# A change to a kernel

A Trainium2 kernel in raw Bass. Each change is traced through the code before it is run; then its result is given, and at the end why.

## The inputs

From the reference program:

~~~python
D_MODEL = 1024
BATCH = 1
SEQ = 128
DEPTH = 2
DEC_BATCH = 1
DEC_SEQ = 512
PAST_LEN = 128
GRID_W = 64
N_EVEN = (DEPTH + 1) // 2
N_ODD = DEPTH // 2
EPS = 1e-6
D_A = D_MODEL // 2
A_BLOCKS = 8
A_BS = D_A // A_BLOCKS
A_CONV = 4
A_C = 8.0
D_B = D_MODEL // 2
POOL_WINDOWS = (2, 4, 8, 16)
B_GROUPS = len(POOL_WINDOWS)
B_GS = D_B // B_GROUPS
D_C = D_MODEL // 2
C_CONV = 31
HEAD_DIM = 64
N_Q_HEADS = (D_MODEL // 2) // HEAD_DIM
N_KV_HEADS = 2
D_ATT = N_Q_HEADS * HEAD_DIM
D_KV = N_KV_HEADS * HEAD_DIM
Q_BLOCK = 128
ROPE_THETA = 10000.0
D_FF = 2816
N_EXPERTS = 8
TOP_K = 2
D_FF_E = 1408
D_IN_EVEN = 2 * D_A + D_B
D_IN_ODD = 2 * D_C + D_ATT + 2 * D_KV
kernel_name = 'hybrid_diffusion_prefix_trunk_step'
~~~

The reference program's inputs, by name, type and shape:

~~~text
x_prompt: float32 [1, 128, 1024]
x_sample: float32 [1, 512, 1024]
c: float32 [1, 1024]
state_rglru: float32 [1, 1, 2, 512]
cache_k: float32 [1, 1, 128, 2, 64]
cache_v: float32 [1, 1, 128, 2, 64]
c_ctx: float32 [1024]
w_mod: float32 [2, 1024, 6144]
b_mod: float32 [2, 6144]
norm1: float32 [2, 1024]
norm2: float32 [2, 1024]
ev_w_in: float32 [1, 1024, 1536]
a_conv_w: float32 [1, 4, 512]
a_conv_b: float32 [1, 512]
a_w_r: float32 [1, 2, 8, 64, 64]
a_b_r: float32 [1, 2, 512]
a_w_i: float32 [1, 2, 8, 64, 64]
a_b_i: float32 [1, 2, 512]
a_lam: float32 [1, 2, 512]
b_w_pool: float32 [1, 4, 128, 128]
b_scale: float32 [1, 512]
ev_w_out: float32 [1, 1024, 1024]
od_w_in: float32 [1, 1024, 1792]
c_conv_w: float32 [1, 31, 512]
c_conv_b: float32 [1, 512]
c_ln_g: float32 [1, 512]
c_ln_b: float32 [1, 512]
q_norm: float32 [1, 64]
k_norm: float32 [1, 64]
od_w_out: float32 [1, 1024, 1024]
ff_w1: float32 [1, 1024, 2816]
ff_w3: float32 [1, 1024, 2816]
ff_w2: float32 [1, 2816, 1024]
moe_w_router: float32 [1, 1024, 8]
moe_b_router: float32 [1, 8]
moe_w1: float32 [1, 8, 1024, 1408]
moe_w3: float32 [1, 8, 1024, 1408]
moe_w2: float32 [1, 8, 1408, 1024]
norm_f: float32 [1024]
~~~

## The kernel

This version passes the check below. Parts that the changes do not touch are left out, as marked.

~~~python
from contextlib import ExitStack
import numpy as np
import concourse.bass as bass
from concourse import mybir
F32 = mybir.dt.float32
F32R = mybir.dt.float32r
I32 = mybir.dt.int32
U32 = mybir.dt.uint32
ALU = mybir.AluOpType
ACT = mybir.ActivationFunctionType
AX_X = mybir.AxisListType.X
AX_XY = mybir.AxisListType.XY
P = 128
D = 1024
KT = D // P
TP, TS = 128, 512
T = TP + TS
TT = T // P
TH = T // 2
# ... lines 20 to 29 left out
NE = 8
# ... lines 31 to 40 left out
HW, H0 = T + 8, 8
EIN, EOUT, FF, OIN, OOUT, MOE = 0, 6, 10, 50, 57, 61
# ... lines 43 to 61 left out
def taken_before(r):
# ... lines 63 to 65 left out
    for n in range(MOE):
# ... lines 67 to 69 left out
WHOLE = (slice(0, D), slice(D, 2 * D))
# ... lines 71 to 82 left out
IDENT, BEFORE, SWAP = range(3)
def hybrid_trunk_step(nc, a):
    ctx = ExitStack()
    with ctx:
        def sem(name):
            return ctx.enter_context(nc.semaphore(name))
        here = [16512]
        def place(name, shape, dt=F32, at=None):
            size = 4
            for n in shape[1:]:
                size *= n
            off = here[0] if at is None else at
            if at is None:
                here[0] += (size + 31) // 32 * 32
            return nc.alloc_sbuf_tensor_at(name, shape, dt, offset=off)
        xT = place("xT", [P, KT, T])
        at_hh, at_hl = here[0], here[0] + 4 * KT * HW
        h_wide = place("h_wide", [P, 2, KT, HW], F32R)
        h_both = h_wide[:, :, :, H0:HW]
        hh, hl = h_wide[:, 0, :, H0:HW], h_wide[:, 1, :, H0:HW]
# ... lines 103 to 108 left out
        at_spare = here[0]
        wg = place("wg", [P, 16, P])
        acc_ff = place("acc_ff", [P, 2, 2, 256], at=at_spare)
        yf = place("yf", [P, NC, HW], at=at_hh)[:, :, H0:HW]
        ii = place("ii", [P, NC, HW], at=at_hl)[:, :, H0:HW]
        mats = place("mats", [P, 3, P])
        ones = place("ones", [P, P])
# ... lines 116 to 130 left out
        iota8 = place("iota8", [P, NE])
        brow = place("brow", [P, NE])
        tok_id = place("tok_id", [P, TT])
        slots = place("slots", [P, TT, 2], I32)
        ids = place("ids", [P, NE, TT], I32)
        ids_now = place("ids_now", [P, TT], I32)
        slot_w = place("slot_w", [P, NE, TT])
# ... lines 138 to 140 left out
        scratch = here[0]
        xrows = place("xrows", [P, TT, D], at=scratch)
        prow = place("prow", [P, 3, P], at=scratch + 4 * TT * D)
        off = scratch
# ... lines 145 to 160 left out
        top = off
        g_both = place("g_both", [P, 2, JT, T], F32R, at=scratch)
        g_hi, g_lo = g_both[:, 0], g_both[:, 1]
        top = max(top, scratch + 8 * JT * T)
        off = scratch
# ... lines 166 to 196 left out
        top = max(top, off)
        pt = [place("pt0", [P, 5, TS], at=at_hh), place("pt1", [P, 5, TS], at=at_hl)]
        ptp = sin_t.rearrange("p (a c) -> p a c", a=4)
        q_wide = place("q_wide", [P, 4, TS], F32R, at=at_spare)
        q_keep = place("q_keep", [P, TS], F32R, at=at_rows)
        at_qf = scratch + 4 * NC * (656 + 688)
        q_tall = place("q_tall", [P, NC, T], F32R, at=at_qf)
        k_high = [place(f"k_high{e}", [P, T], F32R, at=at_tmp + 4 * PADW * e) for e in range(2)]
        k_low = [place("k_low0", [P, T], F32R, at=at_tmp + 8 * PADW), place("k_low1", [P, T], F32R, at=at_qf + 4 * T * (NC + 1))]
# ... lines 206 to 215 stand in the diff
        ix8 = place("ix8", [P, TT, 8], U32)
        ixf = place("ixf", [P, TT, 2])
# ... lines 218 to 231 stand in the diff
        rows_y4 = place("rows_y4", [P, 4, 4, P], at=at_spare)
        rows_y2 = place("rows_y2", [P, 2, TT, P], at=at_spare)
        yb = tmp[:, 0:4:2, :]
        rows_c = place("rows_c", [P, TT, 2, D], at=scratch)
        norm_row = place("norm_row", [P, D], at=at_hh)
        gate_cols = place("gate_cols", [P, 2, KT, P], at=at_hl)
        z_ms, z_rs = rs[:, 0:TT], rs[:, 8:8 + TT]
        W13_END = 2 * (MOE + N_ITEM * (NE - 1) + N_UP)
        h_dram = nc.dram_tensor("h_rows", (T, D), F32).ap()
        y_dram = nc.dram_tensor("y_rows", (Y_TILES, P, D), F32).ap()
        assert top <= nc.sbuf_usable_end, (top, nc.sbuf_usable_end)
        ps = ctx.enter_context(nc.psum_tensor("ps", [P, 8, 512], F32))
# ... lines 244 to 285 left out
        chain = sem("chain")
# ... lines 287 to 321 left out
        kv_stored = sem("kv_stored")
# ... lines 323 to 350 left out
        r_members = sem("r_members")
        r_ranks = sem("r_ranks")
        r_d = sem("r_d")
        r_exp = sem("r_exp")
# ... lines 355 to 362 stand in the diff
        iota_in = sem("iota_in")
        zeros_set = sem("zeros_set")
        y_zero = sem("y_zero")
        ids_copied = sem("ids_copied")
# ... lines 367 to 384 left out
        ident = mats[:, IDENT, :]
        def sil(h, width=TH):
            return tmp[:, h, 0:width]
        def gf(h, width=TH):
# ... lines 389 to 458 left out
        def _(sp):
# ... lines 460 to 580 left out
            sp.dma_start(norm_row[:, :], a["norm_f"].rearrange("(o c) -> o c", o=1).to_broadcast([P, D])).then_inc(x_in, 16)
# ... lines 582 to 587 left out
        def _(act):
            act.dma_start(mats[:, :, :], a["const_mats"].rearrange("m p c -> p m c")).then_inc(mats_in, 16)
# ... lines 590 to 617 left out
            def split_hi(c, i=0, parts=WHOLE, fine=False, which=(0, 1)):
                n, slot = c + 4 * i, ring_of(c) % 4
                for h in which:
                    act.wait_ge(slot_in[slot][h], 16 * (landed(ring_of(c)) + i))
                    if c >= 2:
                        act.wait_ge(gemm_out, 2 * (n - 2) + (h + 1 if fine else 2))
                    act.activation(hi[c % 2][:, parts[h]], raw[slot][:, parts[h]], ACT.Copy).then_inc(hi_done, 1)
# ... lines 625 to 629 left out
            def mod_row(first, count=1):
                for q in range(first, first + count):
# ... lines 632 to 634 left out
                    act.activation(mrow[:, q % 2, :], ps[0:2, mod_bank(q), 0:256], ACT.Copy).then_inc(mod_rows, 1)
# ... lines 636 to 645 left out
            for g in range(1, 10, 2):
# ... lines 647 to 649 left out
                act.activation(xT[:, 4 * q:4 * q + 4, t * P:(t + 1) * P],
                               ps[:, X_BANKS[g % 3], :].rearrange("p (k c) -> p k c", k=4), ACT.Copy).then_inc(x_kept, 1)
# ... lines 652 to 663 left out
            def shift_hi(i, layer, which):
                act.wait_ge(mod_set, i + 1)
                act.activation(sh_h, mod[:, layer, 24 * which:24 * which + KT, :], ACT.Copy).then_inc(n_shift, 1)
# ... lines 667 to 679 left out
            act.activation(wr_hi[:, :, :], wr_raw[:, :, :], ACT.Copy).then_inc(wr_h, 1)
# ... lines 681 to 695 left out
            for c in range(6):
                split_hi(EIN + c + 2)
# ... lines 698 to 731 left out
            act.activation(sm[0:8, 0:16, :].rearrange("p a b -> p (a b)"), ps[0:8, 2, 0:P], ACT.Copy).then_inc(st_kept, 1)
            for c in range(NC):
                act.wait_ge(e_y, c + 1)
                act.activation(hh[:, c, :], tmp[:, 2 + c % 2, 0:T], ACT.Copy).then_inc(e_yhi, 1)
            for c in range(3):
                split_hi(EOUT + c + 2)
# ... lines 738 to 748 left out
            split_hi(FF + 1)
            root(1)
            def ff13_evac(n, j, f):
# ... lines 752 to 758 left out
                for h in range(2):
                    act.wait_ge(f_gate, at + h + 1)
                    act.activation(g_hi[:, j, h * TH:(h + 1) * TH], gf(h), ACT.Copy).then_inc(f_hi, 1)
# ... lines 762 to 766 left out
            for f in range(2):
                n0 = FF + N_ITEM * f
                for j in range(8):
                    ff13_evac(n0 + j, j, f)
                    split_hi(n0 + j + 2)
                for j in (8, 9):
                    ff13_evac(n0 + j, j, f)
                    split_hi(n0 + j + 2, 0, PART)
                split_hi(n0 + N_UP, 0, DOWN)
                ff13_evac(n0 + JT - 1, JT - 1, f)
                split_hi(n0 + N_UP + 1, 0, DOWN)
                for m in range(KT):
                    if f and m == KT - 1:
                        norm2_hi(m)
                    split_hi(n0 + N_UP + m + 2, 0, DOWN if m < KT - 2 else WHOLE)
# ... lines 782 to 791 left out
            for p in range(7):
                split_hi(OIN + p + 2)
# ... lines 794 to 802 left out
            act.activation(vt[:, 2:6, :], ps[:, 4, 0:512].rearrange("p (a b) -> p a b", a=4), ACT.Copy).then_inc(v_kept, 1)
            for j in range(NC):
                act.wait_ge(o_rope, j + 1)
                act.activation(q_wide[HEADS[1], j, :], qf[HEADS[1], j, TP:T], ACT.Copy).then_inc(q_hi, 1)
                if j:
                    act.wait_ge(q_set, j)
                act.activation(q_keep[HEADS[0], :], qf[HEADS[0], j, TP:T], ACT.Copy).then_inc(q_hi, 1)
                act.wait_ge(q_lo, 2 * j + 2)
                act.activation(q_tall[HEADS[0], j, TP:T], q_keep[HEADS[0], :], ACT.Copy).then_inc(q_set, 1)
            act.wait_ge(o_rope, 5)
            act.wait_ge(v_kept, 2)
            for e in range(2):
                for part in (e, 1 - e):
                    act.activation(k_high[e][HEADS[part], :], kk[HEADS[e], :], ACT.Copy).then_inc(q_hi, 1)
            def kept(s):
# ... lines 818 to 821 left out
                if t == 0:
                    act.activation(ptp[:, h % 2, :], ps[:, 4, 0:P], ACT.Copy).then_inc(a_kept, 1)
                else:
                    act.activation(pt[h % 2][:, :, (t - 1) * P:t * P], ps[:, 4:6, :].rearrange("p a b -> p (a b)")[:, 0:T].rearrange("p (k c) -> p k c", k=5),
                                   ACT.Copy).then_inc(a_kept, 1)
            def normed(s):
                width = P if s % TT == 0 else T
                act.wait_ge(a_sum, s + 1)
                act.activation(pp[:, s % 2, 0:width], pp[:, s % 2, 0:width], ACT.Copy, scale=am[:, 3, s % 2:s % 2 + 1]).then_inc(a_norm, 1)
            def head_hi(h):
                act.wait_ge(a_pv, h + 1)
                r = slice(HD * (h // 4), HD * (h // 4) + HD)
                act.activation(hh[r, 4 + h % 4, 0:TP], ps[r, 7, 0:TP], ACT.Copy)
                act.activation(hh[r, 4 + h % 4, TP:T], ps[r, 6, 0:TS], ACT.Copy).then_inc(a_ohi, 1)
# ... lines 836 to 865 left out
            for c in range(NC):
# ... lines 867 to 869 left out
                elif c == 0:
# ... lines 871 to 874 left out
                act.activation(hh[:, c, :], tmp[:, c % 2, 0:T], ACT.Copy).then_inc(l_hi, 1)
            for c in range(4):
                if c < 2:
                    split_hi(OOUT + c + 2)
            squares(3, lambda k: (evac, 2 * (OOUT + k // 2 + 1)))
            root(3)
            for k in range(KT):
                act.wait_ge(n_t, k + 1)
                for lo_t, hi_t, cond in SEGS:
                    last = act.activation(hf[:, k, lo_t:hi_t], tmp[:, 2 + k % 2, lo_t:hi_t], ACT.Identity, bias=mod[:, 1, 24 + k, cond:cond + 1])
# ... lines 885 to 892 stand in the diff
                act.wait_ge(ht_turned, g + 1)
                act.activation(hrows[:, g // 2, 512 * (g % 2):512 * (g % 2) + 512], ps[:, g % 4, :], ACT.Copy).then_inc(ht_kept, 1)
# ... lines 895 to 906 stand in the diff
            def w13(e, width, halves):
                n0, more, f = MOE + N_ITEM * e, (N_ITEM // 4) * e, 2 + e
                token, early = by_token(width, halves), wide(width, halves) and not by_token(width, halves)
                sil2, gf2 = tmp[:, 0:2, 0:width], tmp[:, 2:4, 0:width]
# ... lines 911 to 930 left out
                def kept_pair(p, h=0):
                    inc = 4 // halves
                    if token:
                        act.wait_ge(gemm_out, 2 * (n0 + (2 * p + 3 if p < JP - 1 else N_UP)))
                        act.activation(g_hi[:, 2 * p:2 * p + 2, 0:P], gated_t(p % 2), ACT.Copy).then_inc(f_hi, 4)
                        return
                    act.wait_ge(evac, 2 * (n0 + 2 * p) + inc * (h + 1))
                    act.activation(g_hi[:, 2 * p:2 * p + 2, h * TH:h * TH + width], gf2, ACT.Copy).then_inc(f_hi, inc)
                def kept_odd(h=0):
                    if token:
                        act.wait_ge(gemm_out, 2 * (n0 + N_UP + 1))
                        act.activation(g_hi[:, JT - 1, 0:P], ps[:, 5, 0:P], ACT.Copy).then_inc(f_hi, 2)
                        return
                    act.wait_ge(evac, 2 * (n0 + JT - 1) + 4 // halves * (h + 1))
                    act.activation(g_hi[:, JT - 1, h * TH:h * TH + width], gf(h, width), ACT.Copy).then_inc(f_hi, 2 // halves)
                def ahead(q, which=(0, 1)):
                    parts = WHOLE if q < JT - 1 else PART if q < N_UP else DOWN_PAIR[(q - N_UP) % 2]
                    split_hi(MOE + q, more, parts, halves == 1, which)
# ... lines 949 to 984 left out
            def gather(e):
                size, before = tables(e)
                def tile(g):
                    act.wait_ge(g_turned, before + g + 1)
                    act.activation(hh[:, :, g * P:(g + 1) * P].rearrange("p (a b) c -> p a b c", a=2),
                                   turned_in(g), ACT.Copy).then_inc(g_hi_kept, 1)
                tiles_of(act, size, tile)
            def w2(e, width, halves, last):
                n0, more = MOE + N_ITEM * e + N_UP, (N_ITEM // 4) * e
                token = by_token(width, halves)
                def kept(q):
# ... lines 996 to 999 left out
                    elif q:
                        act.wait_ge(y_turned, KT * e + 2 * q)
                    for h in range(halves):
                        act.wait_ge(gemm_out, 2 * (n0 + 2 * q + 1) + 2 // halves * (h + 1))
                        src = token_in(q % 2, 1) if token else down_in(q, h, halves)[:, :, 0:width]
                        act.activation(yb[:, :, h * TH:h * TH + width], src, ACT.Copy).then_inc(evac, 4 // halves)
                def ahead(r, which=(0, 1)):
                    if r < KT:
                        split_hi(MOE + N_UP + r, more, DOWN_PAIR[r % 2], halves == 1, which)
                    elif not last:
                        split_hi(MOE + N_UP + r, more, WHOLE, halves == 1, which)
# ... lines 1011 to 1040 left out
        def _(pe):
            def passes(out, w_hi, w_lo, v_hi, v_lo, first, last):
                pe.matmul(out, w_hi, v_hi, start=first, stop=False, skip_group_check=True)
                pe.matmul(out, w_hi, v_lo, start=False, stop=False, skip_group_check=True)
                return pe.matmul(out, w_lo, v_hi, start=False, stop=last, skip_group_check=True)
            def passes_wide(bank, width, w_hi, w_lo, both, first, last):
                pe.matmul(ps[:, bank, 0:2 * width].rearrange("p (a c) -> p a c", a=2), w_hi, both, start=first, stop=False, skip_group_check=True)
                return pe.matmul(ps[:, bank, 0:width], w_lo, both[:, 0], start=False, stop=last, skip_group_check=True)
# ... lines 1049 to 1058 left out
            def fold():
                q = waiting.pop()
                pe.wait_ge(mod_rows, among(q) + 1)
                for i in range(2):
                    at = 256 + 2 * (q % N_MOD * 2 + i)
                    last = pe.transpose(ps[:, mod_bank(q), at:at + 2], mrow[:, q % 2, i * P:(i + 1) * P], ident[0:2, 0:2])
                last.then_inc(mod_folded, 1)
            def mod_chunk(q):
                r = ring_of_mod(q)
                w = raw[r % 4][:, :].rearrange("p (k c) -> p k c", k=KT)
                for k in range(KT):
# ... lines 1070 to 1073 left out
                    last = pe.matmul(ps[0:2, mod_bank(q), 0:256], cs[:, k, :], w[:, k, :], start=k == 0, stop=k == KT - 1, skip_group_check=True)
# ... lines 1075 to 1083 left out
            def mod_sum(q, bank):
                pe.wait_ge(mod_acc, among(q) + 1)
                for i in range(2):
                    for c in range(2):
                        at = 336 + 4 * i + 2 * c
                        last = pe.matmul(ps[:, bank, at:at + 2], acc_of(q)[:, c, i * P:(i + 1) * P], ones[:, 0:2], start=True, stop=True, skip_group_check=True)
# ... lines 1090 to 1193 left out
            for u in (1, 0):
                if u == 0:
                    pe.wait_ge(st_last, 1)
                    pe.transpose(ps[0:8, 2, 0:P], sm[:, 8, :], ident).then_inc(st_turned, 1)
# ... lines 1198 to 1264 left out
            for i in range(5):
                pe.wait_ge(o_sq, i + 1)
                for h in range(2):
                    last = pe.matmul(ps[0:10, 4 + h, 0:TH], hsel[:, i, 0:10], tmp[:, i % 2, h * TH:(h + 1) * TH],
                                     start=i == 0, stop=i == 4, skip_group_check=True)
                last.then_inc(o_sum, 1)
            pe.wait_ge(o_var, 1)
            for t in range(4):
                last = pe.transpose(ps[:, 4, t * P:(t + 1) * P], vf[:, (t + 1) * P:(t + 2) * P], ident)
            last.then_inc(v_turned, 1)
            pe.transpose(ps[:, 5, 0:P], vf[:, 0:P], ident)
            pe.transpose(ps[:, 5, P:2 * P], krow[:, :], ident)
# ... lines 1277 to 1284 left out
            def swap(i):
# ... lines 1286 to 1288 left out
                pe.matmul(ps[:, 6, 0:TS], mats[:, SWAP, :], (qf[:, i, :] if i < 4 else kf[:, :])[:, TP:T],
# ... lines 1290 to 1295 left out
            pe.transpose(ps[:, 5, 2 * P:3 * P], kf[:, 0:P], ident).then_inc(v_turned, 1)
            def turn(s):
# ... lines 1298 to 1300 left out
                if s % TT == 0:
                    pe.transpose(ps[:, 4, 0:P], pp[:, s % 2, 0:P], ident).then_inc(a_t, 1)
                    return
                for k in range(5):
                    last = pe.transpose(ps[:, 4 + k // 4, (k % 4) * P:(k % 4 + 1) * P], pp[:, s % 2, k * P:(k + 1) * P], ident)
                last.then_inc(a_t, 1)
            def weigh(h, k):
# ... lines 1308 to 1314 left out
                last = pe.matmul(ps[r, 6, 0:TS], vt[:, 1 + k, r], pt[h % 2][:, k, :], start=k == 0, stop=k == 4, skip_group_check=True)
# ... lines 1316 to 1345 left out
            for c in range(NC):
                for lo_t, hi_t, cond in SEGS:
                    p0 = (0, GC_S - 15)[cond]
                    last = pe.matmul(ps[:, cond, 0:hi_t - lo_t], ones[:, :], vp[:, c, p0:p0 + hi_t - lo_t],
                                     start=c == 0, stop=c == NC - 1, skip_group_check=True)
            last.then_inc(l_mean, 1)
            for c in range(NC):
                pe.wait_ge(l_sq, c + 1)
                for lo_t, hi_t, cond in SEGS:
                    last = pe.matmul(ps[:, 2 + cond, 0:hi_t - lo_t], ones[:, :], tmp[:, c % 2, lo_t:hi_t],
                                     start=c == 0, stop=c == NC - 1, skip_group_check=True)
# ... lines 1357 to 1379 left out
            for t in range(TT):
                last = pe.transpose(ps[:, 4, NE * t:NE * (t + 1)], lgt[:, t * P:(t + 1) * P], ident[0:NE, 0:NE])
            last.then_inc(r_turned, 1)
            for g in range(2 * TT):
                if g >= 4:
                    pe.wait_ge(ht_kept, g - 3)
# ... lines 1386 to 1418 stand in the diff
            def turn_rows(g):
                for k in range(KT):
                    last = pe.transpose(ps[:, 2 + 4 * (g % 2) + k // 4, (k % 4) * P:(k % 4 + 1) * P],
                                        rows_g[:, g % 2, k * P:(k + 1) * P], ident)
# ... lines 1423 to 1442 left out
            def w13(e, width, halves, following):
                n0 = MOE + N_ITEM * e
                token = by_token(width, halves)
                def halves_of(u, k):
                    return [x[(MOE + u) % 2][:, :].rearrange("p (w k c) -> p w k c", w=2, k=k) for x in (hi, lo)]
# ... lines 1448 to 1481 left out
                def turn_gated(p, s):
                    pe.wait_ge(evac, 2 * (n0 + 2 * p) + 4)
                    for j in range(2):
                        last = pe.transpose(ps[:, 4 * s, (2 + j) * P:(3 + j) * P], tmp[:, 2 + j, 0:P], ident)
# ... lines 1486 to 1532 left out
            def w2(e, width, halves, following):
                n0 = MOE + N_ITEM * e + N_UP
                hidden = 2 * JT * (e + 3)
                token = by_token(width, halves)
                def pair(q, between=None):
                    for b in range(2):
# ... lines 1539 to 1542 left out
                        wh, wl = [x[(MOE + b) % 2][:, :].rearrange("p (i k c) -> p i k c", i=2, k=4) for x in (hi, lo)]
# ... lines 1544 to 1572 left out
                def turn_odd():
# ... lines 1574 to 1576 left out
                    return pe.transpose(ps[:, 5, 0:P], tmp[:, 2, 0:P], ident)
                def turn(m):
# ... lines 1579 to 1581 left out
                    for g, rows in gather_tiles(width, halves):
                        last = pe.transpose(ps[0:rows, y_bank(m % 2, g, halves), (g % 4) * P:(g % 4 + 1) * P],
                                            yb[:, m % 2, g * P:g * P + rows], ident)
# ... lines 1585 to 1602 left out
                elif halves == 1:
# ... lines 1604 to 1625 left out
            pe.wait_ge(r_ids, NE)
# ... lines 1627 to 1635 left out
            pe.wait_ge(evac, 2 * (MOE + N_ITEM * NE))
# ... lines 1637 to 1649 left out
        def _(dve):
            links = [0]
            def link(ins):
                links[0] += 1
                ins.then_inc(chain, 1)
                dve.wait_ge(chain, links[0])
            def split_lo(c, i=0, parts=WHOLE, which=(0, 1)):
                n = c + 4 * i
                for h in which:
                    dve.wait_ge(hi_done, 2 * n + h + 1)
                    dve.tensor_tensor(lo[c % 2][:, parts[h]], raw[ring_of(c) % 4][:, parts[h]], hi[c % 2][:, parts[h]].bitcast(F32),
                                      ALU.subtract).then_inc(lo_done, 1)
            dve.memset(prow[:, :, :], 0.0).then_inc(prow_zero, 1)
            dve.memset(ones[:, :], 1.0).then_inc(ones_set, 1)
# ... lines 1664 to 1941 left out
            for f in range(2):
                n0, s0 = FF + N_ITEM * f, (JT + KT) * f
                for j in range(10):
                    ff13_evac(n0 + j, j, f)
                    split_lo(n0 + j + 2, 0, WHOLE if j < 8 else PART)
                    if j == 9:
                        split_lo(n0 + N_UP, 0, DOWN)
                    accumulate(s0 + j)
                ff13_evac(n0 + JT - 1, JT - 1, f)
                split_lo(n0 + N_UP + 1, 0, DOWN)
# ... lines 1952 to 1954 left out
                for m in range(KT):
# ... lines 1956 to 1958 left out
                    split_lo(n0 + N_UP + m + 2, 0, DOWN if m < KT - 2 else WHOLE)
# ... lines 1960 to 1996 left out
            for p in range(7):
                raw_out(6 + p, OIN + p, ODD[p], z_odd)
                split_lo(OIN + p + 2)
# ... lines 2000 to 2053 left out
            for s in range(NH * TT + 8):
                if s < NH * TT:
# ... lines 2056 to 2059 left out
                    if s % TT == 0:
                        dve.tensor_reduce(low, ps[:, 2 * (s % 2), 0:P], AX_X, ALU.min).then_inc(a_max, 1)
# ... lines 2062 to 2099 left out
            for c in range(4):
                residual_pair(c % 2, OOUT + c, c, 1)
                if c < 2:
                    split_lo(OOUT + c + 2)
# ... lines 2104 to 2110 left out
                last.then_inc(n_t, 1)
            t_of(0)
            t_of(1)
            for k in range(KT):
                dve.wait_ge(n_hi, 3 * KT + k + 1)
# ... lines 2116 to 2127 stand in the diff
            for t in range(TT):
                last = dve.max_index(ix8[:, t, :], mx8[:, t, :], lg[:, t, :])
# ... lines 2130 to 2157 stand in the diff
            link(dve.tensor_tensor(cnt[:, 0, :], cnt[:, 1, :], cnt[:, 2, :], ALU.add))
            for i in range(2, len(SIZES) - 1):
                link(dve.tensor_tensor(cnt[:, 0, :], cnt[:, 0, :], cnt[:, 1 + i, :], ALU.add))
            link(dve.tensor_copy(size_of[:, :], cnt[0:1, 0, :]))
            own, one = len(SIZES) + 1, len(SIZES) + 2
            link(dve.tensor_scalar(cnt[:, own, :], cnt[:, 1, :], 0.0, float(TILES[0]), ALU.mult, ALU.add))
            for i in range(len(SIZES) - 1):
                link(dve.scalar_tensor_tensor(out=cnt[:, own, :], in0=cnt[:, 1 + i, :], scalar=float(TILES[i + 1] - TILES[i]), in1=cnt[:, own, :],
                                              op0=ALU.mult, op1=ALU.add))
            link(dve.memset(cnt[:, one, :], 1.0))
            link(dve.tensor_tensor_scan(cnt[:, 0, :], cnt[:, one, :], cnt[:, own, :], 0.0, ALU.mult, ALU.add))
            link(dve.tensor_copy(tiles_after[:, :], cnt[0:1, 0, :]))
# ... lines 2170 to 2204 stand in the diff
            def w13(e, width, halves):
                n0, more, f = MOE + N_ITEM * e, (N_ITEM // 4) * e, 2 + e
                token, summed = by_token(width, halves), wide(width, halves) and not by_token(width, halves)
                sil2, gf2 = tmp[:, 0:2, 0:width], tmp[:, 2:4, 0:width]
                def sum_pair(p):
# ... lines 2210 to 2214 left out
                    dve.tensor_reduce(sil2, b.rearrange("p j (a c) -> p j c a", a=2), AX_X, ALU.add).then_inc(f_silu, 2)
                def gate_pair(p, h=0):
# ... lines 2217 to 2222 left out
                    if summed:
                        b = pair_in(p, 0, 1, halves)[:, :, 0:2 * width]
                        dve.tensor_reduce(gf2, b.rearrange("p j (a c) -> p j c a", a=2), AX_X, ALU.add).then_inc(evac, 2)
# ... lines 2226 to 2238 left out
                def sum_odd():
# ... lines 2240 to 2242 left out
                    dve.tensor_reduce(sil(0, width), b.rearrange("p (a c) -> p c a", a=2), AX_X, ALU.add).then_inc(f_silu, 1)
                def gate_odd(h=0):
# ... lines 2245 to 2248 left out
                    if summed:
                        b = odd_in_bank(0, 1)[:, 0:2 * width]
                        dve.tensor_reduce(gf(0, width), b.rearrange("p (a c) -> p c a", a=2), AX_X, ALU.add).then_inc(evac, 2)
# ... lines 2252 to 2263 left out
                def ahead(q, which=(0, 1)):
                    parts = WHOLE if q < JT - 1 else PART if q < N_UP else DOWN_PAIR[(q - N_UP) % 2]
                    split_lo(MOE + q, more, parts, which)
# ... lines 2267 to 2311 left out
            def w2(e, width, halves, last):
                n0, more = MOE + N_ITEM * e + N_UP, (N_ITEM // 4) * e
                token = by_token(width, halves)
                def rows_of(m):
# ... lines 2316 to 2322 left out
                    elif m >= 2:
# ... lines 2324 to 2327 left out
                    for g, rows in gather_tiles(width, halves):
                        src = yb[:, u, 0:P] if token else ps[0:rows, y_bank(u, g, halves), (g % 4) * P:(g % 4 + 1) * P]
                        ins = dve.tensor_scalar(mine[0:rows, g, :], src,
                                                slot_w[0:rows, bass.ds(e, 1), g:g + 1].rearrange("p a b -> p (a b)"), None, ALU.mult)
                    ins.then_inc(y_rows, 1)
                def add(q):
                    if wide(width, halves) and not token:
                        dve.wait_ge(gemm_out, 2 * (n0 + 2 * q + 2))
                        b = down_in(q, 0, halves)[:, :, 0:2 * width]
                        dve.tensor_reduce(yb[:, :, 0:width], b.rearrange("p i (a c) -> p i c a", a=2), AX_X, ALU.add).then_inc(evac, 4)
                def ahead(r, which=(0, 1)):
                    if r < KT:
                        split_lo(MOE + N_UP + r, more, DOWN_PAIR[r % 2], which)
                    elif not last:
                        split_lo(MOE + N_UP + r, more, WHOLE, which)
# ... lines 2343 to 2372 left out
            for c in range(2):
                for k in range(KT):
                    last = dve.tensor_scalar(gate_cols[:, c, k, :], ones[:, :], gate_of(1, 1, k, c), None, ALU.mult)
# ... lines 2376 to 2396 left out
        def _(pool):
            pool.dma_start(edge[:, :, :], a["const_edge"].rearrange("(o g) c -> o g c", o=1).to_broadcast([P, NC, 16])).then_inc(small_in, 16)
            pool.dma_start(iota8[:, :], a["const_iota"].to_broadcast([P, NE])).then_inc(small_in, 16)
            pool.dma_start(tok_id[:, :], a["const_tok"]).then_inc(small_in, 16)
            pool.dma_start(brow[:, :], a["moe_b_router"].to_broadcast([P, NE])).then_inc(small_in, 16)
# ... lines 2402 to 2422 left out
            with pool.Fori(0, Y_TILES) as i:
                wait_apart(pool, evac, 2 * (FF + i))
                pool.dma_start(y_dram[bass.ds(i, 1)].rearrange("o p (a c) -> p (o a) c", c=P),
                               zeros[:, :].rearrange("p (o c) -> p o c", o=1).to_broadcast([P, D // P, P])).then_inc(y_zero, 16)
# ... lines 2427 to 2431 left out
            for j in range(C_CONV):
# ... lines 2433 to 2435 left out
                else:
                    pool.tensor_scalar(tmp[:, 3, 0:conv_w], gp[:, c, j:j + conv_w], w, None, ALU.mult).then_inc(pchain, 1)
                    pool.wait_ge(pchain, 2 * j)
                    ins = pool.tensor_tensor(vp[:, c, 0:conv_w], vp[:, c, 0:conv_w], tmp[:, 3, 0:conv_w], ALU.add)
                    ins.then_inc(c_pool if j == C_CONV - 1 else pchain, 1)
                    if j < C_CONV - 1:
# ... lines 2442 to 2448 stand in the diff
            def tables(e):
                return (pool.value_load(size_of[0:1, bass.ds(e, 1)], min_val=0, max_val=len(SIZES) - 1),
                        pool.value_load(tiles_before[0:1, bass.ds(e, 1)], min_val=0, max_val=Y_TILES - TT))
            def gather_any(e):
                size, before = tables(e)
                if not isinstance(e, int):
                    wait_apart(pool, g_turned, before)
                pool.tensor_copy(ids_now[:, :], ids[:, bass.ds(e, 1), :].rearrange("p a g -> p (a g)")).then_inc(ids_copied, 1)
# ... lines 2457 to 2486 left out
            pool.wait_ge(r_ids, 1)
# ... lines 2488 to 2492 left out
            pool.wait_ge(r_ids, NE)
# ... lines 2494 to 2505 left out
def shape_constants():
    f = np.float32
    mats = np.zeros((3, P, P), f)
    mats[0] = np.eye(P)
    mats[1] = np.triu(np.ones((P, P)), 1)
# ... lines 2511 to 2514 left out
    mats[2] = swap
    edge = np.ones((4, 16), f)
# ... lines 2517 to 2532 left out
    return {"const_mats": mats, "const_edge": edge,
            "const_cos": np.cos(table).astype(f), "const_sin": np.sin(table).astype(f), "const_hsel": hsel,
            "const_hspread": hspread, "const_iota": np.arange(8, dtype=f)[None],
            "const_tok": (np.arange(P)[:, None] + P * np.arange(5)[None]).astype(f), "const_iota_t": np.arange(640, dtype=f)[None]}
# ... lines 2537 to 2559 left out
~~~

## The check

Each version is built for the chip and then run in the instruction-level simulator with its race detector on. The run must end, and the outputs must be finite and agree with the reference within bounds. A version can fail by a data race, a semaphore race, a deadlock, NaN or inf, wrong values, a read of memory that it has not written, or a refusal by the build. The simulator fills memory that was never written with NaN and refuses most reads of bytes that still belong to an earlier tile.

## Change 1, to the kernel above

~~~diff
--- before.py
+++ after.py
@@ -206,10 +206,14 @@
         HEADS = [slice(0, HD), slice(HD, P)]
         hf = place("hf", [P, KT, T], at=scratch)
         hrows = place("hrows", [P, TT, D], at=scratch + 4 * KT * T)
-        iota_t = place("iota_t", [P, T], at=scratch + 8 * KT * T)
-        hot = [place("hot0", [P, TT, T], F32R, at=scratch + 8 * KT * T + 4 * T),
-               place("hot1", [P, TT, T], F32R, at=scratch)]
-        top = max(top, scratch + 8 * KT * T + 4 * T + 4 * TT * T)
+        iota_p = place("iota_p", [P, P], at=scratch + 8 * KT * T)
+        info = place("info", [P, TT, NE, TT, 4], F32R, at=scratch + 8 * KT * T + 4 * P)
+        at_hot = scratch + 8 * KT * T + 4 * P + 16 * TT * NE * TT
+        hot_a = place("hot_a", [P, 4, TT, P], F32R, at=at_hot)
+        hot_b = place("hot_b", [P, 3, TT, P], F32R, at=at_spare)
+        hot_c = place("hot_c", [P, 1, TT, P], F32R, at=at_hh + 8 * KT * HW - 4 * TT * P)
+        hot = [hot_a[:, e] for e in range(4)] + [hot_b[:, e] for e in range(3)] + [hot_c[:, 0]]
+        top = max(top, at_hot + 16 * TT * P)
         scratch_end, here[0] = here[0], at_tmp
         lg = place("lg", [P, TT, NE])
         mx8 = place("mx8", [P, TT, 8])
@@ -218,14 +222,16 @@
         gw = place("gw", [P, TT, 2])
         comb = place("comb", [P, TT, NE])
         members = place("members", [P, 2, TT, NE])
-        both = place("both", [P, TT, NE])
+        both = place("both", [P, TT + 1, NE])
+        passed = place("passed", [P, TT, NE])
+        block_of = place("block_of", [P, TT, NE])
         rank = place("rank", [P, TT, NE])
         slotf = place("slotf", [P, TT, 2])
         tok_w = place("tok_w", [P, TT, NE, 4], F32R)
         base8 = place("base8", [P, NE])
         cnt = place("cnt", [P, 3 + len(SIZES), NE])
         lgt = place("lgt", [NE, T])
-        info_t = place("info_t", [4, T])
+        own_block = place("own_block", [P, NE * TT, TT])
         assert here[0] <= at_tmp + 16 * PADW
         here[0] = scratch_end
         rows_g = place("rows_g", [P, 2, D], at=at_spare)
@@ -355,8 +361,6 @@
         r_tables = sem("r_tables")
         r_hot = sem("r_hot")
         r_info = sem("r_info")
-        r_info_kept = sem("r_info_kept")
-        r_info_turned = sem("r_info_turned")
         r_ids = sem("r_ids")
         ht_turned = sem("ht_turned")
         ht_kept = sem("ht_kept")
@@ -885,8 +889,6 @@
                 last.then_inc(n_aff, 1)
                 act.wait_ge(n_aff, k + 1)
                 act.activation(hh[:, k, :], hf[:, k, :], ACT.Copy).then_inc(n_hi, 1)
-            for c in range(2):
-                split_hi(MOE + c)
             act.wait_ge(r_mm, 1)
             act.activation(lgt[:, :].rearrange("p (h t) -> p h t", h=2), ps[0:NE, 4:6, 0:TH], ACT.Copy).then_inc(r_mm_kept, 1)
             for g in range(2 * TT):
@@ -895,12 +897,8 @@
                 if g == 3:
                     act.wait_ge(r_d, 1)
                     act.activation(gw[:, :, 1], gw[:, :, 1], ACT.Exp).then_inc(r_exp, 1)
-            for e in range(NE):
-                act.wait_ge(r_info, e + 1)
-                if e:
-                    act.wait_ge(r_info_turned, e)
-                act.activation(info_t[:, :].rearrange("p (h t) -> p h t", h=2), ps[0:4, 4 + 2 * (e % 2):6 + 2 * (e % 2), 0:TH],
-                               ACT.Copy).then_inc(r_info_kept, 1)
+            for c in range(2):
+                split_hi(MOE + c)
             def tables(e):
                 return (act.value_load(size_of[0:1, bass.ds(e, 1)], min_val=0, max_val=len(SIZES) - 1),
                         act.value_load(tiles_before[0:1, bass.ds(e, 1)], min_val=0, max_val=NE * TT))
@@ -1386,33 +1384,18 @@
                 for k in range(4):
                     last = pe.transpose(ps[:, g % 4, k * P:(k + 1) * P], hf[:, 4 * (g % 2) + k, (g // 2) * P:(g // 2 + 1) * P], ident)
                 last.then_inc(ht_turned, 1)
-                if g == 9:
+                if g == 3:
                     pe.wait_ge(r_members, 1)
-                    for t in range(TT + 1):
-                        out = ps[:, 5, NE * t:NE * (t + 1)]
-                        for b in range(min(t, TT)):
-                            last = pe.matmul(out, ones[:, :], both[:, b, :], start=b == 0, stop=t == TT and b == TT - 1, skip_group_check=True)
-                        if t < TT:
-                            last = pe.matmul(out, mats[:, BEFORE, :], both[:, t, :], start=t == 0, stop=True, skip_group_check=True)
-                    last.then_inc(r_ranks, 1)
-            pe.wait_ge(ht_kept, 2 * TT)
-            for e in range(NE + 1):
-                if e < NE:
-                    pe.wait_ge(r_hot, e + 1)
-                    if e >= 2:
-                        pe.wait_ge(r_info_kept, e - 1)
-                    for h in range(2):
-                        for t in range(TT):
-                            last = pe.matmul(ps[0:4, 4 + 2 * (e % 2) + h, 0:TH], tok_w[:, t, e, :], hot[e % 2][:, t, h * TH:(h + 1) * TH],
-                                             start=t == 0, stop=t == TT - 1)
-                    last.then_inc(r_info, 1)
-                if e:
-                    pe.wait_ge(r_info_kept, e)
-                    if e >= 3:
-                        pe.wait_ge(r_ids, e - 2)
-                    for g in range(TT):
-                        last = pe.transpose(ps[:, 2 + (e - 1) % 2, 4 * g:4 * g + 4], info_t[:, g * P:(g + 1) * P], ident[0:4, 0:4])
-                    last.then_inc(r_info_turned, 1)
+                    pe.matmul(ps[:, 5, 0:NE * (TT + 1)], mats[:, BEFORE, :], both[:, :, :].rearrange("p t e -> p (t e)"),
+                              start=True, stop=False, skip_group_check=True)
+                    pe.matmul(ps[:, 5, NE:NE * (TT + 1)], ones[:, :], passed[:, :, :].rearrange("p t e -> p (t e)"),
+                              start=False, stop=True, skip_group_check=True).then_inc(r_ranks, 1)
+            for e in range(NE):
+                pe.wait_ge(r_hot, e + 1)
+                for t in range(TT):
+                    last = pe.matmul(ps[:, 6 + e % 2, 4 * TT * e:4 * TT * (e + 1)], hot[e][:, t, :],
+                                     info[:, t, e, :, :].rearrange("p b c -> p (b c)"), start=t == 0, stop=t == TT - 1, skip_group_check=True)
+                last.then_inc(r_info, 1)
             def tables(e):
                 return (pe.value_load(size_of[0:1, bass.ds(e, 1)], min_val=0, max_val=len(SIZES) - 1),
                         pe.value_load(tiles_before[0:1, bass.ds(e, 1)], min_val=0, max_val=NE * TT))
@@ -2116,12 +2099,16 @@
                 dve.tensor_tensor(hl[:, k, :], hf[:, k, :], hh[:, k, :].bitcast(F32), ALU.subtract).then_inc(n_lo, 1)
                 if k + 2 < KT:
                     t_of(k + 2)
-            for c in range(2):
-                split_lo(MOE + c)
+            def over(ap, width):
+                return ap.to_broadcast([P, TT, width])
+            def each_tile(ap):
+                return over(ap.rearrange("p (o e) -> p o e", o=1), NE)
+            for t in range(TT):
+                for c in (0, 3):
+                    dve.tensor_scalar(tok_w[:, t, :, c], iota8[:, :], 0.0, tok_id[:, t:t + 1], ALU.mult, ALU.add)
+            dve.memset(both[:, TT, :], 0.0)
             dve.wait_ge(r_turned, 1)
-            for t in range(TT):
-                last = dve.tensor_tensor(lg[:, t, :], ps[:, 4, NE * t:NE * (t + 1)], brow[:, :], ALU.add)
-            link(last)
+            link(dve.tensor_tensor(lg[:, :, :], ps[:, 4, 0:NE * TT].rearrange("p (t e) -> p t e", t=TT), each_tile(brow[:, :]), ALU.add))
             for t in range(TT):
                 last = dve.max(mx8[:, t, :], lg[:, t, :])
             link(last)
@@ -2130,28 +2117,53 @@
             link(last)
             dve.tensor_tensor(gw[:, :, 1], mx8[:, :, 1], mx8[:, :, 0], ALU.subtract).then_inc(r_d, 1)
             link(dve.tensor_copy(ixf[:, :, :], ix8[:, :, 0:2]))
-            for t in range(TT):
-                for k in range(2):
-                    last = dve.tensor_scalar(members[:, k, t, :], iota8[:, :], ixf[:, t, k:k + 1], None, ALU.is_equal)
+            for k in range(2):
+                last = dve.tensor_tensor(members[:, k, :, :], each_tile(iota8[:, :]), over(ixf[:, :, k:k + 1], NE), ALU.is_equal)
             link(last)
-            dve.tensor_tensor(both[:, :, :], members[:, 0, :, :], members[:, 1, :, :], ALU.add).then_inc(r_members, 1)
+            link(dve.tensor_tensor(both[:, 0:TT, :], members[:, 0, :, :], members[:, 1, :, :], ALU.add))
+            last = dve.tensor_copy(passed[:, 0, :], both[:, 0, :])
+            for t in range(1, TT):
+                link(last)
+                last = dve.tensor_tensor(passed[:, t, :], passed[:, t - 1, :], both[:, t, :], ALU.add)
+            last.then_inc(r_members, 1)
             dve.wait_ge(r_exp, 1)
             link(dve.tensor_scalar(gw[:, :, 0], gw[:, :, 1], 1.0, None, ALU.add))
             link(dve.reciprocal(gw[:, :, 0], gw[:, :, 0]))
             link(dve.tensor_tensor(gw[:, :, 1], gw[:, :, 1], gw[:, :, 0], ALU.mult))
-            for t in range(TT):
-                link(dve.tensor_scalar(comb[:, t, :], members[:, 1, t, :], gw[:, t, 1:2], None, ALU.mult))
-                last = dve.scalar_tensor_tensor(out=comb[:, t, :], in0=members[:, 0, t, :], scalar=gw[:, t, 0:1], in1=comb[:, t, :],
-                                                op0=ALU.mult, op1=ALU.add)
+            for k in range(2):
+                last = dve.tensor_tensor(members[:, k, :, :], members[:, k, :, :], over(gw[:, :, k:k + 1], NE), ALU.mult)
             link(last)
+            link(dve.tensor_tensor(comb[:, :, :], members[:, 0, :, :], members[:, 1, :, :], ALU.add))
             link(dve.tensor_copy(tok_w[:, :, :, 1], comb[:, :, :]))
             dve.tensor_tensor(tok_w[:, :, :, 2], comb[:, :, :], tok_w[:, :, :, 1].bitcast(F32), ALU.subtract)
-            for t in range(TT):
-                for c in (0, 3):
-                    last = dve.tensor_scalar(tok_w[:, t, :, c], iota8[:, :], 0.0, tok_id[:, t:t + 1], ALU.mult, ALU.add)
+            for k in range(2):
+                last = dve.tensor_tensor(members[:, k, :, :], each_tile(iota8[:, :]), over(ixf[:, :, k:k + 1], NE), ALU.is_equal)
             link(last)
             dve.wait_ge(r_ranks, 1)
+            link(dve.tensor_copy(rank[:, :, :], ps[:, 5, 0:NE * TT].rearrange("p (t e) -> p t e", t=TT)))
             link(dve.tensor_copy(cnt[:, 0, :], ps[:, 5, NE * TT:NE * (TT + 1)]))
+            slot_of = comb
+            link(dve.scalar_tensor_tensor(out=slot_of[:, :, :], in0=rank[:, :, :], scalar=1.0, in1=both[:, 0:TT, :], op0=ALU.add, op1=ALU.mult))
+            link(dve.tensor_scalar(slot_of[:, :, :], slot_of[:, :, :], -1.0, None, ALU.add))
+            link(dve.tensor_scalar(block_of[:, :, :], slot_of[:, :, :], float(P), None, ALU.is_ge))
+            for b in range(2, TT):
+                link(dve.scalar_tensor_tensor(out=block_of[:, :, :], in0=slot_of[:, :, :], scalar=float(P * b), in1=block_of[:, :, :],
+                                              op0=ALU.is_ge, op1=ALU.add))
+            link(dve.scalar_tensor_tensor(out=slot_of[:, :, :], in0=block_of[:, :, :], scalar=-float(P), in1=slot_of[:, :, :],
+                                          op0=ALU.mult, op1=ALU.add))
+            for b in range(TT):
+                last = dve.tensor_scalar(own_block[:, :, b], block_of[:, :, :].rearrange("p t e -> p (t e)"), float(b), None, ALU.is_equal)
+            link(last)
+            dve.wait_ge(iota_in, 16)
+            for c in range(4):
+                last = dve.tensor_tensor(info[:, :, :, :, c].rearrange("p t e b -> p (t e) b"), own_block[:, :, :],
+                                         tok_w[:, :, :, c:c + 1].bitcast(F32).rearrange("p t e c -> p (t e) c").to_broadcast([P, NE * TT, TT]), ALU.mult)
+            link(last)
+            dve.wait_ge(ht_turned, 2 * TT)
+            for e in range(NE):
+                for t in range(TT):
+                    last = dve.tensor_scalar(hot[e][:, t, :], iota_p[:, :], slot_of[:, t, e:e + 1], None, ALU.is_equal)
+                last.then_inc(r_hot, 1)
             for i, (width, halves) in enumerate(SIZES[:-1]):
                 last = dve.tensor_scalar(cnt[:, 1 + i, :], cnt[:, 0, :], float(width), None, ALU.is_gt)
             link(last)
@@ -2170,35 +2182,19 @@
             link(dve.tensor_tensor(cnt[:, 0, :], cnt[:, 0, :], cnt[:, own, :], ALU.subtract))
             dve.tensor_scalar(base8[:, :], cnt[:, 0, :], float(P), None, ALU.mult)
             dve.tensor_copy(tiles_before[:, :], cnt[0:1, 0, :]).then_inc(r_tables, 1)
-            link(dve.tensor_copy(rank[:, :, :], ps[:, 5, 0:NE * TT].rearrange("p (t e) -> p t e", t=TT)))
-            for t in range(TT):
-                last = dve.tensor_tensor(lg[:, t, :], rank[:, t, :], base8[:, :], ALU.add)
-            link(last)
+            for p in range(2):
+                dve.wait_ge(r_info, NE - 1 + p)
+                v = ps[:, 6 + p, 0:4 * TT * NE].rearrange("p (e g c) -> p e g c", e=NE, c=4)[:, p:NE:2]
+                dve.tensor_copy(ids[:, p:NE:2, :], v[:, :, :, 0])
+                link(dve.tensor_copy(slot_w[:, p:NE:2, :], v[:, :, :, 1]))
+                dve.tensor_tensor(slot_w[:, p:NE:2, :], slot_w[:, p:NE:2, :], v[:, :, :, 2], ALU.add).then_inc(r_ids, NE // 2)
+            for c in range(2):
+                split_lo(MOE + c)
+            link(dve.tensor_tensor(lg[:, :, :], rank[:, :, :], each_tile(base8[:, :]), ALU.add))
             for k in range(2):
-                link(dve.tensor_tensor(comb[:, :, :], lg[:, :, :], members[:, k, :, :], ALU.mult))
-                link(dve.tensor_reduce(slotf[:, :, k], comb[:, :, :], AX_X, ALU.add))
+                link(dve.tensor_tensor(mx8[:, :, :], lg[:, :, :], members[:, k, :, :], ALU.mult))
+                link(dve.tensor_reduce(slotf[:, :, k], mx8[:, :, :], AX_X, ALU.add))
             link(dve.tensor_copy(slots[:, :, :], slotf[:, :, :]))
-            link(dve.scalar_tensor_tensor(out=rank[:, :, :], in0=rank[:, :, :], scalar=1.0, in1=both[:, :, :], op0=ALU.add, op1=ALU.mult))
-            link(dve.tensor_scalar(rank[:, :, :], rank[:, :, :], -1.0, None, ALU.add))
-            def info(e):
-                dve.wait_ge(r_info_turned, e + 1)
-                v = ps[:, 2 + e % 2, 0:4 * TT].rearrange("p (g c) -> p g c", c=4)
-                dve.tensor_copy(ids[:, e, :], v[:, :, 0])
-                link(dve.tensor_copy(slot_w[:, e, :], v[:, :, 1]))
-                dve.tensor_tensor(slot_w[:, e, :], slot_w[:, e, :], v[:, :, 2], ALU.add).then_inc(r_ids, 1)
-            dve.wait_ge(iota_in, 16)
-            for e in range(NE):
-                if e == 1:
-                    dve.wait_ge(ht_turned, 2 * TT)
-                elif e >= 2:
-                    dve.wait_ge(r_info, e - 1)
-                for t in range(TT):
-                    last = dve.tensor_scalar(hot[e % 2][:, t, :], iota_t[:, :], rank[:, t, e:e + 1], None, ALU.is_equal)
-                last.then_inc(r_hot, 1)
-                if e >= 2:
-                    info(e - 2)
-            for e in range(NE - 2, NE):
-                info(e)
             def tables(e):
                 return (dve.value_load(size_of[0:1, bass.ds(e, 1)], min_val=0, max_val=len(SIZES) - 1),
                         dve.value_load(tiles_before[0:1, bass.ds(e, 1)], min_val=0, max_val=NE * TT))
@@ -2442,7 +2438,7 @@
                         pool.wait_ge(pchain, 2 * j + 1)
             pool.wait_ge(kv_stored, 32)
             pool.wait_ge(evac, 2 * MOE)
-            pool.dma_start(iota_t[:, :], a["const_iota_t"].to_broadcast([P, T])).then_inc(iota_in, 16)
+            pool.dma_start(iota_p[:, :], a["const_iota_t"][:, 0:P].to_broadcast([P, P])).then_inc(iota_in, 16)
             for t in range(TT):
                 pool.wait_ge(ht_kept, 2 * (t + 1))
                 pool.dma_start(h_dram[t * P:(t + 1) * P, :], hrows[:, t, :]).then_inc(out_rows[t] if t < 4 else h_stored, 16)
~~~

### Trace

1. The hunks in order.
- Layout: `iota_t` and two ping-pong `hot` buffers become `iota_p`, `info`, `hot_a` (experts 0-3), `hot_b` at `at_spare` (4-6) and `hot_c` at the end of `h_wide` (7).
- Small tiles at `at_tmp`: `both` grows to TT+1, `passed`, `block_of` and `own_block` are new, and `info_t` goes.
- Semaphores `r_info_kept` and `r_info_turned` go.
- ACT: `split_hi(MOE + c)` moves behind the `ht_kept` loop, and the `info_t` evacuation goes.
- PE: two rank matmuls in bank 5 at g==3, then info matmuls in banks 6 and 7. The `ht_kept, 2 * TT` wait and the transposes go.
- DVE: broadcast forms, prefix sums, block split and all hots; ids are read in two halves with `r_ids` += 4; `split_lo` and `slots` come later.
- Pool: a 128-column iota DMA.

2. Space. `hf` and `hrows` take 20480 bytes each, `iota_p` 512, `info` 16·5·8·5 = 3200 and `hot_a` 4·5·128·4 = 10240. The end is scratch + 54912, against 56320 before. `hot_b` is 7680 bytes inside the 8192 of `wg`. `hot_c` is the last 2560 bytes of `h_wide`: with HW = 648 that is exactly `hl[:, 7, :]`. At `at_tmp`, `info_t` (2560) leaves, and about 1150 bytes arrive. No limit is approached.

3. Are the ranks right? The first matmul, `start=True`, writes columns 0:48 with BEFORE times `both`; tile 5 is the memset zero. The second, `start=False`, adds ones times `passed` into 8:48. Tile t gains `passed[t-1]`, the sum of tiles 0..t-1, and columns 40:48 gain `passed[4]`, the total. The Trainium skill (PSUM) says a matmul without first_mm adds where the bit is set, and the first matmul set all 48. Bank 5 was last read by ACT into `lgt`; `r_members` follows `r_turned`, which follows that copy. The counts come out as before.

4. Can g==3 lock? PE increments `ht_turned` to 4, then waits for `r_members`. DVE needs only `r_turned`, issued before the loop. DVE then waits for `r_exp`; ACT reaches it after `ht_turned` 4 and `r_d`, and `r_d` precedes `r_members`. PE goes on to g=4 with `ht_kept` 1. No cycle.

5. Do the early writes to `tok_w` and `both[:, TT]` hit live `tmp`? They now precede the `r_turned` wait. `t_of` fills `tmp[:, 2 + k % 2]` and ACT reads it before `n_aff` and `n_hi`. DVE has waited for `n_hi` ≥ 3·KT+8 at k=7, so the last ACT read is over; PE's squares preceded `root(3)`. Closed.

6. Slot arithmetic. `slot_of = (rank+1)*both - 1` gives -1 for a nonmember and the rank for a member. Slot 300: `block_of` = 1 (≥128) + 1 (≥256) = 2, and the slot becomes 44. Slot -1 keeps block 0 and stays -1, matching no `iota_p`. For slot 300, `own_block[..., 2]` is 1, so the info matmul puts its four values in partition 44, columns 20e+8..20e+11. DVE reads `v[:, :, :, 0]` as (e, g): ids[44, e, 2]. Slot 0 lands at [0, e, 0] and slot 639 at [127, e, 4]. `(t e)` merges in `info`: the t step is 160 = 8·20. Multiplying by 0 or 1 keeps the F32R hi and lo parts unchanged.

7. Aliasing of `comb` and `members`. `members` is weighted in place, summed into `comb`, then rebuilt from `ixf`; the link after the sum closes that overwrite. `slot_of` overwrites `comb` only after linked instructions behind the `tok_w[..., 2]` read. `rank` is never modified now, so `lg = rank + base8` uses raw ranks, and the slot products use binary members again.

8. Info matmuls. e=0 goes to bank 6 columns 0:20, e=1 to bank 7 at 20:40, e=6 to bank 6 at 120:140, e=7 to bank 7 at 140:160. Each `start=True` clears the bank's bits but not data, and each group of five ends before the next opens. Operands are F32R on both sides with fp32 output, and outputs are 20 columns.

9. Does DVE read a bank under PE? p=0 waits for `r_info` 7: experts 0..6 are finished, so only e=7 in bank 7 can be running while bank 6 is read. p=1 waits for 8. `v[:, p:NE:2]` touches only written columns. `turn_rows(1)` writes banks 6 and 7; `pe.wait_ge(r_ids, NE)` stands ahead of the expert calls, and 8 comes only with the p=1 add, after its reads.

10. Gather DMA against `hot_b`: `rows_g` shares `at_spare`, and Pool goes at `r_ids` ≥ 1. That value first appears as 4, after `r_info` 7, so hots 4, 5 and 6 have been consumed. `ids[:, 0]` is written by the p=0 copy, and the p=1 copy writes odd experts only. Hot 7 is in `hl`; DVE writes gathered `hl` only after PE's row transposes, which PE issues behind the e=7 matmul, and after its own `r_info` 8.

11. First writes of the hots. `info`, `hot_a` and `iota_p` lie over old scratch. DVE waits for `iota_in`, behind Pool's `kv_stored` and `evac, 2 * MOE`. `hot_c` over `hl` waits for `ht_turned` 10, behind the router matmuls on PE. `hot_b`'s older users, `wg`, `q_wide` and `acc_ff`, belong to the even mixer, attention and the FF phase, finished by then.

12. Removed wait `ht_kept, 2 * TT`: could PE overwrite banks 0-3 while ACT empties them? The info matmuls use 6 and 7 only. `turn_rows` needs gathered rows, which need `h_dram`, whose stores follow `ht_kept` up to 10. Closed through the DMA.

13. Late `slots` work: does ACT overwrite `lg`, `members` or `mx8` in `tmp` with expert 0's silu? `split_lo` precedes this work, but PE's first gate matmuls also need `hl` from DVE's gather step, which follows `slots` in DVE order. ACT's silu follows those matmuls. The final Pool reader of `slots` comes after expert row stores, themselves after `y_rows` from DVE. The wait lines inside the gather are left out.

14. Moved splits: ACT and DVE handle 61 and 62 in the same relative order, so `hi_done` counts hold. Neither router work nor `ht` copies need those weights.

15. Weighing. No step leaves an open fault. The riskiest access is the gather DMA into `rows_g` over `hot_b`; `dve.wait_ge(r_info, NE - 1 + p)` ahead of the first `r_ids` increment closes it. The next is the late `slots` work in `tmp`, closed by DVE order before the gathered `hl`. The forecast is a pass.

Verdict before the run: it passes the check (chance of passing: 86 in 100).

### Result

The version passed the check.

## Why change 1 passed

A near version failed with a data race:

~~~text
RaceCondition: Single-core race (core 0)
WRITE(info_127) without proper synchronization with prior op READ(vt_108) that updates kv_stored to 32, but this WRITE only waited on kv_stored >= 0. The prior op is SDMA packets on HWDGE queue of Activation (qActDynamicHW) engines 0,1,2,3,4,5,6,7,8,9,10,11,12,13,14,15 (#28 on engine 0).
Prior Instruction I-2181 : ACT DMACopy out=[dt.float32@out_new_v_dram_set:[[128, 128], [1, 128]]] in=[dt.float32@vt_108_set:[[768, 128], [1, 128]]] queue=qActDynamicHW mode=Copy oob_is_err=True cce_op=AluOpType.bypass single_packet=False ant_dge_precooked=True  update:S[kv_stored]+=16
[cut]
~~~

From that version to this one:

~~~diff
--- before.py
+++ after.py
@@ -2155,9 +2155,9 @@
                 last = dve.tensor_scalar(own_block[:, :, b], block_of[:, :, :].rearrange("p t e -> p (t e)"), float(b), None, ALU.is_equal)
             link(last)
+            dve.wait_ge(iota_in, 16)
             for c in range(4):
                 last = dve.tensor_tensor(info[:, :, :, :, c].rearrange("p t e b -> p (t e) b"), own_block[:, :, :],
                                          tok_w[:, :, :, c:c + 1].bitcast(F32).rearrange("p t e c -> p (t e) c").to_broadcast([P, NE * TT, TT]), ALU.mult)
             link(last)
-            dve.wait_ge(iota_in, 16)
             dve.wait_ge(ht_turned, 2 * TT)
             for e in range(NE):
~~~

The new `info` tile starts at `scratch + 8 * KT * T + 4 * P`, and the message shows that its bytes overlap `vt`. ACT's DMA to `new_v_dram` reads `vt` and adds 16 to `kv_stored`. It is not a DVE instruction, and DVE's queue order does not cover it.

DVE has no printed wait of its own on `kv_stored` before `info`. The order comes through Pool: `pool.wait_ge(kv_stored, 32)`, then the `iota_p` DMA with `.then_inc(iota_in, 16)`, then `dve.wait_ge(iota_in, 16)`. In this version that wait stands ahead of the four `info` writes, so it protects `info` as well as `iota_p`.

The near version has the same wait after those writes. Its message says that WRITE(info_127) `only waited on kv_stored >= 0` against READ(vt_108), which brings the semaphore to 32. Moving the one line is the whole difference, and this version passed.

The kernel before the change had its `hot` writes after the same wait and no `info` write before it. The deciding rule comes from the message, and the Trainium skill's DMA page agrees: the full completion increment, once waited for, orders later work behind a DMA.

The trace in hindsight. The forecast was right. Step 11 decided it: `info` lies over old scratch and "DVE waits for `iota_in`, behind Pool's `kv_stored`". It did not say that the wait must precede the `info` writes, and step 15 ranked `rows_g` over `hot_b` as riskiest instead. The byte totals 54912 and 56320, bits over columns 0:48, `ht_kept` 1 at g=4, slot 300 and the `r_info` counts recount correctly. Steps 9, 10 and 13 rest partly on left-out lines for the expert calls and gather. The pass settles those doubts for the simulator run only; nothing was run on a chip.

To carry over. When a change puts a new tile over a region whose last reader is a DMA, find the wait that carries that DMA's completion to the writing engine, even through another engine's semaphore. Then check that it stands before the first write to every tile in the region, not only before the tile it is named for.
